# A change to a kernel

A Trainium2 kernel in raw Bass. Each change is traced through the code before it is run; then its result is given, and at the end why.

## The inputs

From the reference program:

~~~python
D_MODEL = 1024
BATCH = 1
SEQ = 256
DEPTH = 2
N_A_LAYERS = DEPTH // 2
N_B_LAYERS = DEPTH - N_A_LAYERS
PLE_DIM = 256
D_FF = 2816
EPS = 1e-6
N_SUBNORMS = 8
MLSTM_HEADS = 4
MLSTM_DV = D_MODEL // MLSTM_HEADS
MLSTM_DK = MLSTM_DV // 2
MLSTM_CHUNK = 128
MLSTM_QK_W = MLSTM_HEADS * MLSTM_DK
MLSTM_IN = 2 * MLSTM_QK_W + 2 * D_MODEL + 2 * MLSTM_HEADS
DIFF_HEAD_DIM = 64
DIFF_HEADS = D_MODEL // (2 * DIFF_HEAD_DIM)
Q_BLOCK = 128
DEPTH_2 = 1
D_CONV = D_MODEL
CONV_WIDTH = 3
N_HEADS = 16
HEAD_DIM = 64
D_ATTN = N_HEADS * HEAD_DIM
ATTN_PATTERNS = ((128, 1), (512, 4), (2048, 16))
QB = 128
IN_COLS = 4 * D_CONV + 4 * D_ATTN + 2 * D_MODEL
_drawn_inputs = setup_inputs
def setup_inputs(seed=0):
    out = dict(first_inputs(seed))
    for name, value in second_inputs(seed + 1).items():
        if name != "x":
            out[name + "_2"] = value
    return out
def setup_inputs(seed=0):
    import zlib
    import numpy as np
    out = dict(_drawn_inputs(seed))
    spreads = {}
    factors = {'norm_g_2': 8.0, 'b_merge_2': 42.401, 'final_g_2': 7.35, 'w_out_attn_2': 3.569}
    for name, (base, spread) in spreads.items():
        noise = np.random.default_rng([zlib.crc32(name.encode()), seed]).standard_normal(out[name].shape)
        drawn = base * np.exp(spread * noise) if base else spread * noise
        out[name] = jnp.asarray(drawn.astype(out[name].dtype))
    for name, factor in factors.items():
        out[name] = (out[name] * factor).astype(out[name].dtype)
    return out
~~~

## The kernel

This version passes the check below. Parts that the changes do not touch are left out, as marked.

~~~python
import math
from contextlib import ExitStack
import numpy as np
import concourse.bass as bass
from concourse import mybir
F32 = mybir.dt.float32
F32R = mybir.dt.float32r
BF16 = mybir.dt.bfloat16
I32 = mybir.dt.int32
ALU = mybir.AluOpType
ACT = mybir.ActivationFunctionType
AX = mybir.AxisListType.X
P = 128
TILES = 2
D = 1024
KT = D // P
# ... lines 17 to 19 left out
EPS = 1e-6
SLOT = 2048
# ... lines 22 to 27 stand in the diff
MH, MDK, MDV = 4, 128, 256
DH = 8
LAM0 = 0.8 - 0.6 * math.exp(-0.3)
AH, AD = 16, 64
LCOLS = 3 * P
FFN_SLOTS = 3 * NIT
_N = dict(F0=FFN_SLOTS, MI=12, MO=4, F1=FFN_SLOTS, P0=5, KV=8, F2=FFN_SLOTS, DQ=4, DO=4,
          F3=FFN_SLOTS, P1=5, HI=40, HC=4, HA=4, HO=4)
S = {}
_at = 0
for _k, _v in _N.items():
    S[_k] = _at
# ... lines 40 to 43 left out
PRE = dict(F0=0, MI=1, F1=2, P0=3, KV=4, F2=4, DQ=5, F3=6, P1=7, HI=8)
# ... lines 45 to 58 left out
class At:
    def __init__(self, s, turn=None):
        self.s, self.turn = s, turn
        self.raw, self.spl = s % NRAW, s % NSPL
    def plus(self, n):
        return At(self.s + n, self.turn)
    def count(self, n=0):
        return self.s + 1 + n if self.turn is None else self.turn * NSPL + (self.s + 1 + n)
    def raw_count(self):
        base = 32 * (self.s // NRAW + 1)
        return base if self.turn is None else self.turn * (32 * NSPL // NRAW) + base
# ... lines 70 to 77 left out
def program(nc, A, out):
    ctx = ExitStack()
    with ctx:
        def sb(name, shape, dt=F32):
            return ctx.enter_context(nc.sbuf_tensor(name, shape, dt))
        def sem(name):
            return ctx.enter_context(nc.semaphore(name))
        w_raw = sb("w_raw", [P, NRAW, SLOT])
        w_hi = sb("w_hi", [P, NSPL, SLOT], F32R)
        w_lo = sb("w_lo", [P, NSPL, SLOT], F32R)
        xT_hi = sb("xT_hi", [P, KT, TILES * P], F32R)
        xT_lo = sb("xT_lo", [P, KT, TILES * P], F32R)
# ... lines 90 to 94 left out
        squares = sb("squares", [P, D], BF16)
        ident = sb("ident", [P, P])
        causal = sb("causal", [P, LCOLS])
# ... lines 98 to 105 left out
        rstd = sb("rstd", [P, 20])
# ... lines 107 to 113 left out
        def area(at, *shape):
            n = int(np.prod(shape))
            assert at + n <= ARENA, (at, shape)
            v = arena[:, at:at + n]
            if len(shape) == 2:
                v = v.rearrange("p (a b) -> p a b", a=shape[0])
            if len(shape) == 3:
                v = v.rearrange("p (a b c) -> p a b c", a=shape[0], b=shape[1])
            return v
# ... lines 123 to 127 left out
        kT = area(11776, 8, 256)
        v_sh = area(9728, TILES, D)
# ... lines 130 to 138 stand in the diff
        dstat = area(9632, 2, 16)
        hstat = area(9664, 64)
# ... lines 141 to 151 left out
        at = 1024
# ... lines 153 to 178 left out
        rows2 = area(8320, P)
        iota_i = arena[:, 8448:8448 + LCOLS].bitcast(I32)
# ... lines 181 to 186 stand in the diff
        raw_landed = [sem(f"raw_landed{i}") for i in range(NRAW)]
        hi_ready = sem("hi_ready")
# ... lines 189 to 191 left out
        lo_ready = sem("lo_ready")
        tile0_used = sem("tile0_used")
        slot_used = sem("slot_used")
# ... lines 195 to 199 left out
        rstd_ready = sem("rstd_ready")
# ... lines 201 to 209 left out
        consts_ready = sem("consts_ready")
# ... lines 211 to 227 left out
        def pair(c, t):
            return (gu[:, t, :], acc[:, t, 0:512], acc[:, t, 512:1024])[c % 3]
        def x_count(n, t, half):
            return 4 * n + 2 * t + half + 1
# ... lines 232 to 240 stand in the diff
        m_gt_in_psum = sem("m_gt_in_psum")
        m_gt_ready = sem("m_gt_ready")
# ... lines 243 to 270 left out
        m_hsums = sem("m_hsums")
        m_y_ready = sem("m_y_ready")
# ... lines 273 to 278 stand in the diff
        d_scores = sem("d_scores")
        d_negmax = sem("d_negmax")
        d_exped = sem("d_exped")
        d_dif_ready = sem("d_dif_ready")
        d_dt_in_psum = sem("d_dt_in_psum")
        d_dt_ready = sem("d_dt_ready")
        d_o_in_psum = sem("d_o_in_psum")
        d_o_ready = sem("d_o_ready")
        d_y_ready = sem("d_y_ready")
# ... lines 288 to 309 left out
        def _(sp):
# ... lines 311 to 331 left out
            def ffn(name, w_in, w_out):
# ... lines 333 to 353 left out
                a = At(s0 + FFN_SLOTS - 4)
                up(NIT - 1, a, 0)
# ... lines 356 to 366 stand in the diff
                    load(slot, [(dst[:, 2 * k:2 * k + 2, :],
                                 src[:, 4 * j + 2 * k:4 * j + 2 * k + 2, col:col + 512]) for k in range(2)])
            def ple(name, w_proj, w_gate):
                slot = At(S[name])
                dst = w_raw[:, slot.raw, :].rearrange("p (f c) -> p f c", f=2)
                src = w_proj.rearrange("(f p) c -> p f c", p=P)
                load(slot, [(dst[:, f, :], src[:, f, :]) for f in range(2)])
                linear(S[name] + 1, w_gate, (0, 512))
            both = (0, 512)
            ffn("F0", A["w_ffn_in"][0, 0], A["w_ffn_out"][0, 0])
            linear(S["MI"], A["mlstm_w_in"][0], [512 * c for c in range(6)])
            linear(S["MO"], A["mlstm_w_out"][0], both)
            ffn("F1", A["w_ffn_in"][0, 1], A["w_ffn_out"][0, 1])
            ple("P0", A["w_ple_proj"][0], A["w_ple_gate"][0])
# ... lines 381 to 387 stand in the diff
            linear(S["HC"], A["w_out_conv_2"][0], both)
            linear(S["HA"], A["w_out_attn_2"][0], both)
            linear(S["HO"], A["w_o_2"][0], both)
# ... lines 391 to 395 left out
        def _(pool):
# ... lines 397 to 399 left out
            pool.memset(ident[:], 0.0).then_inc(consts_ready, 1)
            pool.memset(causal[:], 0.0).then_inc(consts_ready, 1)
            pool.memset(upto[:], 1.0).then_inc(consts_ready, 1)
            pool.memset(ones[:], 1.0).then_inc(consts_ready, 1)
            pool.memset(last_row[:], 0.0).then_inc(consts_ready, 1)
            pool.wait_ge(consts_ready, 5)
            pool.affine_select(out=ident[:], in_=ident[:], compare_op=ALU.not_equal, fill=1.0, base=0,
                               pattern=[[-1, P]], channel_multiplier=1).then_inc(consts_ready, 1)
            pool.affine_select(out=causal[:, 0:P], in_=causal[:, 0:P], compare_op=ALU.is_ge, fill=FAR, base=0,
                               pattern=[[-1, P]], channel_multiplier=1).then_inc(consts_ready, 1)
            pool.affine_select(out=causal[:, P:LCOLS], in_=causal[:, P:LCOLS], compare_op=ALU.is_ge, fill=FAR,
                               base=P, pattern=[[-1, 2 * P]], channel_multiplier=1).then_inc(consts_ready, 1)
            pool.affine_select(out=upto[:], in_=upto[:], compare_op=ALU.is_ge, fill=0.0, base=0,
# ... lines 413 to 422 stand in the diff
            with pool.Fori(0, TOTAL // NSPL - 1) as i:
                for j in range(NSPL):
                    subtract(At(NSPL + j, i))
# ... lines 426 to 428 left out
        def _(act):
            linked = [0]
            def link(ins):
                linked[0] += 1
                ins.then_inc(act_link, 1)
                act.wait_ge(act_link, linked[0])
            def round_hi(slot):
                act.wait_ge(raw_landed[slot.raw], slot.raw_count())
# ... lines 437 to 439 left out
            def ahead(slot):
                if slot.turn is not None or slot.s + AHEAD < TOTAL:
                    round_hi(slot.plus(AHEAD))
# ... lines 443 to 445 left out
            def sum_of(j, t, src):
                if sum_no(j, t):
                    act.wait_ge(sums_ready, sum_no(j, t))
                nc.scalar.activation(squares[:], src, ACT.Square,
                                     accum_out=ssq[:, 2 * j + t:2 * j + t + 1]).then_inc(sums_ready, 1)
# ... lines 451 to 457 left out
            def t_hi(q, t):
                for half in range(2):
                    u = 4 * T[q] + 2 * t + half
                    act.wait_ge(t_scaled, psum_units(u))
                    nc.scalar.copy(xT_hi[:, 4 * half:4 * half + 4, tok(t)],
                                   t_bank(q, t, half).rearrange("p (k c) -> p k c", k=4)
                                   ).then_inc(t_hi_ready, 1)
# ... lines 465 to 475 left out
            def acc_sum(name, last_slot):
                def post_sum(t):
                    act.wait_ge((tile0_used, slot_used)[t], last_slot + 1)
                    sum_of(2 * POST[name] + 1, t, acc[:, t, :])
                return post_sum
# ... lines 481 to 555 left out
            def out_linear(name, following):
                s0 = S[name]
                ahead(At(s0))
                ahead(At(s0 + 1))
                boundary(following, acc_sum(name, s0 + 3), lambda: ahead(At(s0 + 2)), lambda: ahead(At(s0 + 3)))
            def mlstm():
# ... lines 562 to 602 left out
                def head_sums(t):
                    act.wait_ge(m_h_ready, t + 1)
                    for h in range(MH):
                        ins = nc.scalar.activation(squares[:, MDV * h:MDV * h + MDV],
                                                   m_h[:, t, MDV * h:MDV * h + MDV], ACT.Square,
                                                   accum_out=m_hssq[:, 4 * t + h:4 * t + h + 1])
# ... lines 609 to 619 left out
                output_gate(5, 1)
                t_hi("MO", 1)
# ... lines 622 to 672 stand in the diff
                def r(t):
                    return rstd[:, 2 * m + t:2 * m + t + 1]
                def step(k):
# ... lines 676 to 784 left out
            act.dma_start(p_nat, A["p"][1, 0].rearrange("(t p) c -> p t c", p=P)).then_inc(p_landed, 16)
# ... lines 786 to 794 left out
            ahead(At(S["KV"] + 6))
            t_hi("F2", 0)
# ... lines 797 to 808 stand in the diff
            ffn("F3", "P1")
            act.wait_ge(x_ready, x_count(6, 1, 1))
            load_gain(A["norm_g"][1, 7])
# ... lines 812 to 814 left out
        def _(dve):
            linked = [0]
            def link(ins):
                linked[0] += 1
                ins.then_inc(dve_link, 1)
                dve.wait_ge(dve_link, linked[0])
            v = nc.vector
            def rsqrt_steps(sums, mean, z, tmp, inv_n):
# ... lines 823 to 839 left out
            def t_units(q, t, halves=(0, 1)):
                def scale(u):
# ... lines 842 to 850 left out
                def low(u):
# ... lines 852 to 854 left out
                    v.tensor_tensor(xT_lo[:, to[0], to[1]], t_bank(q, t, half).rearrange("p (k c) -> p k c", k=4),
                                    xT_hi[:, to[0], to[1]].bitcast(F32), ALU.subtract).then_inc(t_lo_ready, 1)
# ... lines 857 to 860 left out
            def pre_norm(name, t):
                m = PRE[name]
                norm_steps(2 * m, t)
# ... lines 864 to 870 stand in the diff
                    if before:
                        before(t)
                    else:
                        dve.wait_ge((tile0_used, slot_used)[t], last_slot + 1)
                    norm_steps(2 * n + 1, t)
                    i = 2 * (2 * n + 1) + t
                    for half in range(2):
                        cols = slice(512 * half, 512 * half + 512)
# ... lines 879 to 884 left out
                        v.scalar_tensor_tensor(x[:, t, cols], y, weight * ZS, x[:, t, cols],
                                               ALU.mult, ALU.add).then_inc(x_ready, 1)
                    if between and not t:
                        t_units(following, t, (0,))
# ... lines 889 to 895 stand in the diff
                    dve.wait_ge(rstd_ready, 2 * m + 2)
                def iteration(n, turn):
                    def turns(per, c):
                        return c if turn is None else turn * per + c
                    def hidden(t):
                        dve.wait_ge(silu_ready, turns(4, 2 * NIT * f + 2 * n + t + 1))
                        if n and t == 0:
                            dve.wait_ge(ht_in_psum, turns(2, ht_count(f, n - 1)))
                        v.scalar_tensor_tensor(hs[:, t, :], gu[:, t, CH:2 * CH], rstd[:, 2 * m + t:2 * m + t + 1],
                                               sg[:, t, :], ALU.mult, ALU.mult).then_inc(h_ready, 1)
                    hidden(0)
                    if n < NIT - 1:
                        hidden(1)
                        dve.wait_ge(ht_hi_ready, turns(2, ht_count(f, n)))
                        v.tensor_tensor(hT_lo[:], tb[:, 0, :].rearrange("p (k c) -> p k c", k=2),
                                        hT_hi[:].bitcast(F32), ALU.subtract).then_inc(ht_lo_ready, 1)
                        return
                    def hidden_lo(t):
                        dve.wait_ge(ht_hi_ready, ht_count(f, n, t))
                        v.tensor_tensor((hT_lo, xT_lo)[t][:, 0:2, tok(t)],
                                        tb[:, t, 0:2 * P].rearrange("p (k c) -> p k c", k=2),
                                        (hT_hi, xT_hi)[t][:, 0:2, tok(t)].bitcast(F32), ALU.subtract
# ... lines 918 to 924 stand in the diff
                    for d in (0, 1):
                        iteration(2 + d, i)
                iteration(NIT - 1, None)
            def p_lo(layer):
                dve.wait_ge(pt_hi_ready, layer + 1)
                v.tensor_tensor(pT_lo[:], (acc[:, 1, 0:512], tb[:, 1, :])[layer].rearrange("p (k c) -> p k c", k=2),
                                pT_hi[:].bitcast(F32), ALU.subtract).then_inc(pt_lo_ready, 1)
            def ple(name, layer, gain_no, following):
                def gated(t):
                    dve.wait_ge(gate_ready, 4 * layer + 2 * t + 2)
                    v.tensor_tensor(acc[:, t, :], acc[:, t, :], gate_sb[:, t, :], ALU.mult).then_inc(hb_ready, 1)
                    dve.wait_ge(hb_ready, 2 * layer + t + 1)
                boundary(name, gain_no, 1.0, None, following, before=gated)
            def mlstm():
# ... lines 939 to 1042 left out
                def gate_gain(c, t):
                    dve.wait_ge(m_o_gate, 2 * (c - 4) + t + 1)
                    cols = slice(512 * (c - 4), 512 * (c - 4) + 512)
# ... lines 1046 to 1049 left out
                for t in range(TILES):
# ... lines 1051 to 1053 left out
                    for h in range(MH):
                        if h == 2:
                            link(gate_gain(5, t))
                        cols = slice(MDV * h, MDV * h + MDV)
# ... lines 1058 to 1061 left out
                    if t == 0:
                        second_h()
# ... lines 1064 to 1134 stand in the diff
                dve.wait_ge(rstd_ready, 2 * m + 2)
                def r(t):
                    return rstd[:, 2 * m + t:2 * m + t + 1]
                def bank(c, t):
                    return acc[:, t, 512 * (c % 2):512 * (c % 2) + 512]
                def step(k):
                    h = k
                    if h < AH:
# ... lines 1143 to 1145 left out
                        s, st = h_sc[:, h % 2, :], h_mx[:, h % 2, :]
# ... lines 1147 to 1248 left out
                    dve.wait_ge((tile0_used, slot_used)[t], S["HA"] + 4)
# ... lines 1250 to 1254 left out
                    dve.wait_ge((tile0_used, slot_used)[t], S["HO"] + 4)
# ... lines 1256 to 1315 left out
                        dve.wait_ge((tile0_used, slot_used)[t], S["KV"] + 2 * c + 2)
# ... lines 1317 to 1327 left out
        def _(pe):
            mm = nc.tensor.matmul
            def has_t(q, t, half):
                pe.wait_ge(t_lo_ready, 4 * T[q] + 2 * t + half + 1)
# ... lines 1332 to 1351 left out
            def by_tile(s0, count, q, outs, amid):
                for t in range(TILES):
                    for i in range(count):
                        across_tile(At(s0 + i), i % 2, t, outs(i // 2, t), q if i < 2 else None)
                        if i == max(1, count - 2) and amid[t]:
                            amid[t]()
# ... lines 1358 to 1375 left out
            def t_units(q, t, src, wait, halves=(0, 1)):
                for half in halves:
                    u = 4 * T[q] + 2 * t + half
                    wait(half)
                    if u >= 2:
                        pe.wait_ge(t_lo_ready, u - 1)
                    for k in range(4):
                        ins = nc.tensor.transpose(t_bank(q, t, half)[:, tok(k)], src(4 * half + k), ident[:])
                    ins.then_inc(t_in_psum, 1)
            def t_of_x(name, t, halves=(0, 1)):
                n = PRE[name]
                def wait(half):
                    if n:
                        pe.wait_ge(x_ready, x_count(n - 1, t, half))
                    elif half == 0:
                        pe.wait_ge(x_landed[t], 16)
                t_units(name, t, lambda k: x[:, t, tok(k)], wait, halves)
# ... lines 1393 to 1463 left out
            def acc_outs(c, t):
                return acc[:, t, 512 * c:512 * c + 512]
# ... lines 1466 to 1487 left out
            def mlstm():
# ... lines 1489 to 1533 left out
                def scores(t):
                    pe.wait_ge(m_pl_ready, 3 + t)
                    for h in range(MH):
                        ins = mm(tb[:, t, tok(h)], m_qT[:, h, tok(t)], m_kT[:, h, tok(t)], start=True, stop=True)
                    ins.then_inc(m_scores_in_psum, 1)
# ... lines 1539 to 1588 left out
                def t_of_h(t):
                    t_units("MO", t, lambda k: m_h[:, t, tok(k)], lambda half: pe.wait_ge(m_y_ready, t + 1))
                chunk(5, {0: first_numerator, 1: second_numerator, 2: lambda: t_of_h(0)})
# ... lines 1592 to 1651 stand in the diff
                    h = k
                    if h < AH:
# ... lines 1654 to 1696 left out
                by_tile(s0, 4, "HI", acc_outs, (lambda: t_of_x("HI", 1), None))
# ... lines 1698 to 1725 left out
                by_tile(S["HA"], 4, "HA", acc_outs, (lambda: t_of_a(1), lambda: t_of_m(0)))
                by_tile(S["HO"], 4, "HO", gu_tb, (lambda: t_of_m(1), None))
# ... lines 1728 to 1757 left out
            by_tile(S["KV"], 4, "KV", pair, (lambda: t_of_x("KV", 1), None))
            pe.wait_ge(kv_copied, 3)
            by_tile(S["KV"] + 4, 4, None, lambda c, t: pair(c + 2, t), (turn_keys_and_p, t_of_x_again))
# ... lines 1761 to 1783 left out
~~~

## The check

Each version is built for the chip and then run in the instruction-level simulator with its race detector on. The run must end, and the outputs must be finite and agree with the reference within bounds. A version can fail by a data race, a semaphore race, a deadlock, NaN or inf, wrong values, a read of memory that it has not written, or a refusal by the build. The simulator fills memory that was never written with NaN and refuses most reads of bytes that still belong to an earlier tile.

## Change 1, to the kernel above

~~~diff
--- before.py
+++ after.py
@@ -22,6 +22,7 @@
 NRAW = 3
 NSPL = 6
 AHEAD = 4
+PART = 512
 FAR = -1.0e30
 MAGIC = 1597463007.0
 ZS = -1.0 / 8192.0
@@ -130,9 +131,9 @@
         kn = area(3072, TILES, D)
         qn = area(2048, TILES, D)
         qT = area(4096, 8, 256)
-        sc_ = area(6144, 2, 768)
-        dif = area(7680, 2, LCOLS)
-        difT = area(8448, 2, LCOLS)
+        o_sq = area(6144, 2, 512)
+        dif = area(7680, 2, 256)
+        difT = area(8448, 2, 256)
         lamv = area(9216, 256)
         lamp = area(9472, 8)
         subln = area(9500, 1)
@@ -181,6 +182,8 @@
         iand_i = arena[:, 8832:8832 + 2 * LCOLS].bitcast(I32)
         build = area(9600, 4, LCOLS)
         bg_bc = sb("bg_bc", [P, 8])
+        mask_bf = sb("mask_bf", [P, P], BF16)
+        ident_bf = sb("ident_bf", [P, P], BF16)
         acc = ctx.enter_context(nc.psum_tensor("acc", [P, TILES, D], F32))
         gu = ctx.enter_context(nc.psum_tensor("gu", [P, TILES, 512], F32))
         tb = ctx.enter_context(nc.psum_tensor("tb", [P, 2, 512], F32))
@@ -232,9 +235,17 @@
         def tok(t):
             return slice(t * P, (t + 1) * P)
         def t_bank(q, t, half):
-            if q in ("KV", "HI", "HA", "HO") or (q in ("P0", "P1") and t):
+            if q in ("KV", "HI", "HA", "HO", "DO") or (q in ("P0", "P1") and t):
                 return acc[:, t, 512 * half:512 * half + 512]
             return tb[:, half, :]
+        def d_step(i):
+            return (0, (2 * i, 2 * i + 1)) if i < 4 else (1, (i - 4,))
+        D_STEPS = 12
+        D_GROUP_AT = (1, 3, 7, 11)
+        d_lv = gu[:, 1, 0:128].rearrange("p (a d) -> p a d", a=2)
+        d_norm = tb[:, 1, 0:16]
+        def d_score(i, a, k, w):
+            return gu[:, i % 2, 256 * a + w * k:256 * a + w * k + w]
         def ht_count(f, n, t=0):
             return (NIT + 1) * f + n + 1 + t
         wg_split = sem("wg_split")
@@ -273,6 +284,8 @@
         d_landed = sem("d_landed")
         d_lam = sem("d_lam")
         d_lamexp = sem("d_lamexp")
+        d_lam_split = sem("d_lam_split")
+        d_mask_ready = sem("d_mask_ready")
         d_qn_ready = sem("d_qn_ready")
         d_pl_in_psum = sem("d_pl_in_psum")
         d_pl_ready = sem("d_pl_ready")
@@ -356,11 +369,9 @@
                 up(NIT - 1, a.plus(1), 1)
                 down(NIT - 2, a.plus(2))
                 down(NIT - 1, a.plus(3))
-            def linear(s0, w, cols, halves_first=False):
+            def linear(s0, w, cols):
                 src = w.rearrange("(k p) c -> p k c", p=P)
                 order = [(c, j) for c in cols for j in range(2)]
-                if halves_first:
-                    order = [(c, j) for j in range(2) for c in cols]
                 for i, (col, j) in enumerate(order):
                     slot = At(s0 + i)
                     dst = w_raw[:, slot.raw, :].rearrange("p (k c) -> p k c", k=4)
@@ -381,7 +392,7 @@
             linear(S["KV"], A["w_kv"], [512 * c for c in range(4)])
             ffn("F2", A["w_ffn_in"][1, 0], A["w_ffn_out"][1, 0])
             linear(S["DQ"], A["diff_w_q"][0], both)
-            linear(S["DO"], A["diff_w_out"][0], both, halves_first=True)
+            linear(S["DO"], A["diff_w_out"][0], both)
             ffn("F3", A["w_ffn_in"][1, 1], A["w_ffn_out"][1, 1])
             ple("P1", A["w_ple_proj"][1], A["w_ple_gate"][1])
             linear(S["HI"], A["w_in_2"][0], [512 * c for c in H_ORDER])
@@ -413,10 +424,16 @@
                                pattern=[[1, P]], channel_multiplier=-1).then_inc(consts_ready, 1)
             pool.affine_select(out=last_row[:], in_=last_row[:], compare_op=ALU.not_equal, fill=1.0,
                                base=-(P - 1), pattern=[[0, P]], channel_multiplier=1).then_inc(consts_ready, 1)
+            pool.wait_ge(consts_ready, 10)
+            pool.tensor_copy(mask_bf[:], causal[:, 0:P]).then_inc(d_mask_ready, 1)
+            pool.tensor_copy(ident_bf[:], ident[:]).then_inc(d_mask_ready, 1)
             def subtract(slot):
                 pool.wait_ge(hi_ready, slot.count())
-                pool.tensor_tensor(w_lo[:, slot.spl, :], w_raw[:, slot.raw, :],
-                                   w_hi[:, slot.spl, :].bitcast(F32), ALU.subtract).then_inc(lo_ready, 1)
+                for part in range(SLOT // PART):
+                    cols = slice(PART * part, PART * part + PART)
+                    ins = pool.tensor_tensor(w_lo[:, slot.spl, cols], w_raw[:, slot.raw, cols],
+                                             w_hi[:, slot.spl, cols].bitcast(F32), ALU.subtract)
+                ins.then_inc(lo_ready, 1)
             pool.wait_ge(lo_ready, 2)
             for s in range(2, NSPL):
                 subtract(At(s))
@@ -622,51 +639,81 @@
                 load_gain(A["norm_g"][0, 3])
                 out_linear("MO", "F1")
             def diff():
-                s0 = S["DQ"]
-                ahead(At(s0 + 1))
+                m, s0 = PRE["DQ"], S["DQ"]
+                def evacuate(t, half):
+                    act.wait_ge(rstd_ready, 2 * m + t + 1)
+                    act.wait_ge((tile0_used, slot_used)[t], s0 + 2 * half + 2)
+                    cols = slice(512 * half, 512 * half + 512)
+                    nc.scalar.activation(qn[:, t, cols], acc[:, t, cols], ACT.Copy,
+                                         scale=rstd[:, 2 * m + t:2 * m + t + 1]).then_inc(d_qn_ready, 1)
+                def turned_q(t, half):
+                    act.wait_ge(d_pl_in_psum, 2 * t + half + 1)
+                    nc.scalar.activation(qT[:, 4 * half:4 * half + 4, tok(t)],
+                                         acc[:, t, 512 * half:512 * half + 512].rearrange("p (k c) -> p k c", k=4),
+                                         ACT.Copy, scale=0.125).then_inc(d_pl_ready, 1)
+                def exps(i):
+                    t, hh = d_step(i)
+                    act.wait_ge(d_negmax, i + 1)
+                    st = dstat[:, i % 2, :]
+                    n = len(hh)
+                    w = 256 // n
+                    for a in range(2):
+                        for k in range(n):
+                            e = d_score(i, a, k, w)
+                            c = n * a + k
+                            ins = nc.scalar.activation(e, e, ACT.Exp, bias=st[:, c:c + 1],
+                                                       accum_out=st[:, 4 + c:5 + c])
+                    ins.then_inc(d_exped, 1)
+                def turned(i):
+                    act.wait_ge(d_dt_in_psum, i + 1)
+                    if i >= 2:
+                        act.wait_ge(d_o_in_psum, i - 1)
+                    nc.scalar.copy(difT[:, i % 2, :], tb[:, 0, 0:256]).then_inc(d_dt_ready, 1)
+                def squares_of(g):
+                    t, half = g // 2, g % 2
+                    act.wait_ge(d_o_in_psum, D_GROUP_AT[g] + 1)
+                    nc.scalar.activation(o_sq[:, half, :], acc[:, t, 512 * half:512 * half + 512], ACT.Square
+                                         ).then_inc(d_o_ready, 1)
+                evacuate(0, 0)
+                evacuate(0, 1)
                 act.wait_ge(d_lam, 1)
                 nc.scalar.activation(lamp[:, 2:4], lamp[:, 0:2], ACT.Exp).then_inc(d_lamexp, 1)
+                turned_q(0, 0)
+                turned_q(0, 1)
+                ahead(At(s0 + 1))
+                exps(0)
+                evacuate(1, 0)
+                exps(1)
+                turned(0)
                 ahead(At(s0 + 2))
-                for w in range(4):
-                    if w == 2:
-                        ahead(At(s0 + 3))
-                    act.wait_ge(d_pl_in_psum, w + 1)
-                    nc.scalar.copy(qT[:, 4 * (w % 2):4 * (w % 2) + 4, tok(w // 2)],
-                                   tb[:, w % 2, :].rearrange("p (k c) -> p k c", k=4)).then_inc(d_pl_ready, 1)
-                for step in range(DH + 3):
-                    h = step
-                    if h < DH:
-                        act.wait_ge(d_negmax, 4 * h + 4)
-                        for t in range(TILES):
-                            for a in range(2):
-                                e = sc_[:, h % 2, LCOLS * a + P * t:LCOLS * a + P * t + P * (t + 1)]
-                                i = 2 * t + a
-                                ins = nc.scalar.activation(e, e, ACT.Exp, scale=-1.0, bias=dstat[:, h % 2, 4 + i:5 + i],
-                                                           accum_out=dstat[:, h % 2, 8 + i:9 + i])
-                        ins.then_inc(d_exped, 1)
-                    h = step - 2
-                    if 0 <= h < DH:
-                        act.wait_ge(d_dt_in_psum, h + 1)
-                        if h >= 2:
-                            act.wait_ge(d_o_in_psum, h - 1)
-                        nc.scalar.copy(difT[:, h % 2, :], acc[:, 0, 512 * (h % 2):512 * (h % 2) + LCOLS]
-                                       ).then_inc(d_dt_ready, 1)
-                    h = step - 3
-                    if 0 <= h < DH:
-                        act.wait_ge(d_o_in_psum, h + 1)
-                        src = acc[:, 1, 512 * (h % 2):512 * (h % 2) + 2 * P].rearrange("p (t c) -> p t c", t=2)
-                        nc.scalar.copy(qn[:, :, tok(h)], src)
-                        if h:
-                            act.wait_ge(d_o_ready, h)
-                        for t in range(TILES):
-                            i = 8 * (h // 4) + 4 * t + h % 4
-                            ins = nc.scalar.activation(squares[:, tok(t)], src[:, t, :], ACT.Square,
-                                                       accum_out=hstat[:, i:i + 1])
-                        ins.then_inc(d_o_ready, 1)
-                act.wait_ge(d_o_ready, DH)
-                t_hi("DO", 0)
+                exps(2)
+                turned(1)
+                evacuate(1, 1)
+                exps(3)
+                squares_of(0)
+                turned_q(1, 0)
+                turned(2)
+                turned_q(1, 1)
+                turned(3)
+                ahead(At(s0 + 3))
+                squares_of(1)
+                for i in range(4, D_STEPS):
+                    exps(i)
+                    if i >= 6:
+                        turned(i - 2)
+                    if i == 5:
+                        t_hi("DO", 0)
+                    if i == 6:
+                        ahead(At(S["DO"]))
+                    if i == 9:
+                        squares_of(2)
+                turned(D_STEPS - 2)
+                turned(D_STEPS - 1)
+                squares_of(3)
+                ahead(At(S["DO"] + 1))
                 t_hi("DO", 1)
-                out_linear("DO", "F3")
+                s0 = S["DO"]
+                boundary("F3", acc_sum("DO", s0 + 3), lambda: ahead(At(s0 + 2)), lambda: ahead(At(s0 + 3)))
             def hybrid():
                 m, s0 = PRE["HI"], S["HI"]
                 act.wait_ge(rstd_ready, 2 * m + 2)
@@ -797,12 +844,12 @@
             ahead(At(S["KV"] + 7))
             t_hi("F2", 1)
             ahead(At(S["F2"]))
+            act.dma_start(lamv, A["diff_lambda"][0].rearrange("(o a) d -> o (a d)", o=1).broadcast_to([P, 256])
+                          ).then_inc(d_landed, 16)
+            act.dma_start(subln, A["diff_subln"].rearrange("o d -> d o")).then_inc(d_landed, 16)
             ffn("F2", "DQ")
             act.wait_ge(x_ready, x_count(4, 1, 1))
             load_gain(A["norm_g"][1, 3])
-            act.dma_start(lamv, A["diff_lambda"][0].rearrange("(o a) d -> o (a d)", o=1).broadcast_to([P, 256])
-                          ).then_inc(d_landed, 16)
-            act.dma_start(subln, A["diff_subln"].rearrange("o d -> d o")).then_inc(d_landed, 16)
             diff()
             act.wait_ge(x_ready, x_count(5, 1, 1))
             load_gain(A["norm_g"][1, 5])
@@ -864,7 +911,7 @@
                 i = 4 * m + t
                 v.tensor_scalar(rstd[:, 2 * m + t:2 * m + t + 1], zed[:, i:i + 1], ZS, None, ALU.mult
                                 ).then_inc(rstd_ready, 1)
-            def boundary(name, gain_no, weight, last_slot, following, before=None, between=None):
+            def boundary(name, gain_no, weight, last_slot, following, before=None, between=None, last_norm=True):
                 n = POST[name]
                 dve.wait_ge(gain_landed, 16 * gain_no)
                 for t in range(TILES):
@@ -889,7 +936,8 @@
                         t_units(following, t, (1,))
                     else:
                         t_units(following, t)
-                    pre_norm(following, t)
+                    if not t or last_norm:
+                        pre_norm(following, t)
             def ffn(name, gain_no, following):
                 f, m, s0 = FFN_NO[name], PRE[name], S[name]
                 if name != "F2":
@@ -918,7 +966,7 @@
                                         ).then_inc(ht_lo_ready, 1)
                     hidden_lo(0)
                     boundary(name, gain_no, 0.5, s0 + FFN_SLOTS - 1, following,
-                             between=(lambda: hidden(1), lambda: hidden_lo(1)))
+                             between=(lambda: hidden(1), lambda: hidden_lo(1)), last_norm=following != "DQ")
                 for n in range(2):
                     iteration(n, None)
                 with dve.Fori(0, (NIT - 3) // 2) as i:
@@ -1064,71 +1112,79 @@
                     t_units("MO", t)
                 boundary("MO", 3, 1.0, S["MO"] + 3, "F1")
             def diff():
-                m, s0 = PRE["DQ"], S["DQ"]
+                lam = lamv.rearrange("p (a u d) -> p a u d", a=2, u=2)
                 dve.wait_ge(d_landed, 32)
-                for a in range(2):
-                    link(v.tensor_tensor(lamv[:, 128 * a:128 * a + 64], lamv[:, 128 * a:128 * a + 64],
-                                         lamv[:, 128 * a + 64:128 * a + 128], ALU.mult))
-                v.tensor_reduce(lamp[:, 0:2], lamv.rearrange("p (a d) -> p a d", a=2)[:, :, 0:64], AX, ALU.add
-                                ).then_inc(d_lam, 1)
+                link(v.tensor_copy(d_lv, lam[:, :, 0, :]))
+                link(v.tensor_tensor(d_lv, d_lv, lam[:, :, 1, :], ALU.mult))
+                v.tensor_reduce(lamp[:, 0:2], d_lv, AX, ALU.add).then_inc(d_lam, 1)
+                pre_norm("DQ", 1)
                 dve.wait_ge(d_lamexp, 1)
-                link(v.tensor_tensor(lamp[:, 4:5], lamp[:, 3:4], lamp[:, 2:3], ALU.subtract))
-                link(v.tensor_scalar(lamp[:, 5:6], lamp[:, 4:5], -LAM0, None, ALU.add))
-                dve.wait_ge(rstd_ready, 2 * m + 2)
-                for t in range(TILES):
-                    dve.wait_ge((tile0_used, slot_used)[t], s0 + 4)
-                    for half in range(2):
-                        cols = slice(512 * half, 512 * half + 512)
-                        v.tensor_scalar(qn[:, t, cols], acc[:, t, cols], rstd[:, 2 * m + t:2 * m + t + 1], 0.125,
-                                        ALU.mult, ALU.mult).then_inc(d_qn_ready, 1)
-                for step in range(DH + 1):
-                    h = step
-                    if h < DH:
-                        dve.wait_ge(d_scores, h + 1)
-                        if h >= 2:
-                            dve.wait_ge(d_dif_ready, h - 1)
-                        s, st = sc_[:, h % 2, :], dstat[:, h % 2, :]
-                        for t in range(TILES):
-                            for a in range(2):
-                                cols = slice(P * t, P * t + P * (t + 1))
-                                i = 4 + 2 * t + a
-                                v.tensor_tensor_reduce(s[:, LCOLS * a + P * t:LCOLS * a + P * t + P * (t + 1)],
-                                                       (tb, gu)[a][:, h % 2, cols], causal[:, cols], -1.0, 3.0e38,
-                                                       ALU.add, ALU.min, st[:, i:i + 1]).then_inc(d_negmax, 1)
-                    h = step - 1
-                    if h >= 0:
-                        dve.wait_ge(d_exped, h + 1)
-                        s, st = sc_[:, h % 2, :], dstat[:, h % 2, :]
-                        link(v.reciprocal(st[:, 12:16], st[:, 8:12]))
-                        rr = st[:, 12:16].rearrange("p (t a) -> p t a", t=2)
-                        link(v.tensor_scalar(rr[:, :, 1:2], rr[:, :, 1:2], lamp[:, 5:6], None, ALU.mult))
-                        if h >= 2:
-                            dve.wait_ge(d_dt_in_psum, h - 1)
-                        d = dif[:, h % 2, :]
-                        v.tensor_scalar(d[:, 0:P], s[:, 0:P], st[:, 12:13], None, ALU.mult)
-                        link(v.tensor_scalar(d[:, P:LCOLS], s[:, P:LCOLS], st[:, 14:15], None, ALU.mult))
-                        v.scalar_tensor_tensor(d[:, 0:P], s[:, LCOLS:LCOLS + P], st[:, 13:14], d[:, 0:P],
-                                               ALU.mult, ALU.add)
-                        v.scalar_tensor_tensor(d[:, P:LCOLS], s[:, LCOLS + P:2 * LCOLS], st[:, 15:16], d[:, P:LCOLS],
-                                               ALU.mult, ALU.add).then_inc(d_dif_ready, 1)
-                def norms(g):
-                    dve.wait_ge(d_o_ready, 4 * g + 4)
-                    c = 8 * g
-                    rsqrt_steps(hstat[:, c:c + 8], hstat[:, 16 + c:24 + c], hstat[:, 32 + c:40 + c],
-                                hstat[:, 48 + c:56 + c], 1.0 / P)
-                def normed(g, t):
-                    c = 32 + 8 * g + 4 * t
-                    y = qn[:, t, 512 * g:512 * g + 512].rearrange("p (h c) -> p h c", h=4)
-                    return v.tensor_tensor(y, y, hstat[:, c:c + 4].unsqueeze(2).broadcast_to([P, 4, P]), ALU.mult)
-                norms(0)
-                normed(0, 0).then_inc(d_y_ready, 1)
-                t_units("DO", 0, (0,))
-                norms(1)
-                normed(1, 0).then_inc(d_y_ready, 1)
-                t_units("DO", 0, (1,))
-                normed(0, 1)
-                normed(1, 1).then_inc(d_y_ready, 1)
-                t_units("DO", 1)
+                link(v.tensor_scalar(lamp[:, 5:6], lamp[:, 3:4], lamp[:, 2:3], -LAM0, ALU.subtract, ALU.add))
+                def maxima(i):
+                    t, hh = d_step(i)
+                    dve.wait_ge(d_scores, i + 1)
+                    n = len(hh)
+                    v.tensor_reduce(dstat[:, i % 2, 0:2 * n], gu[:, i % 2, :].rearrange("p (k c) -> p k c", k=2 * n),
+                                    AX, ALU.max, negate=True).then_inc(d_negmax, 1)
+                def difference(i):
+                    t, hh = d_step(i)
+                    n = len(hh)
+                    w = 256 // n
+                    st = dstat[:, i % 2, :]
+                    dve.wait_ge(d_exped, i + 1)
+                    link(v.reciprocal(st[:, 8:8 + 2 * n], st[:, 4:4 + 2 * n]))
+                    if i >= 2:
+                        dve.wait_ge(d_dt_in_psum, i - 1)
+                    for k in range(n):
+                        cols = slice(w * k, w * k + w)
+                        ins = v.tensor_scalar(dif[:, i % 2, cols], d_score(i, 1, k, w), st[:, 8 + n + k:9 + n + k],
+                                              lamp[:, 5:6], ALU.mult, ALU.mult)
+                    link(ins)
+                    for k in range(n):
+                        cols = slice(w * k, w * k + w)
+                        ins = v.scalar_tensor_tensor(dif[:, i % 2, cols], d_score(i, 0, k, w), st[:, 8 + k:9 + k],
+                                                     dif[:, i % 2, cols], ALU.mult, ALU.add)
+                    ins.then_inc(d_dif_ready, 1)
+                def sums(g):
+                    half = g % 2
+                    dve.wait_ge(d_o_ready, g + 1)
+                    return v.tensor_reduce(hstat[:, 4 * g:4 * g + 4],
+                                           o_sq[:, half, :].rearrange("p (h c) -> p h c", h=4), AX, ALU.add)
+                def norms(t):
+                    c = slice(8 * t, 8 * t + 8)
+                    z, mean, tmp = hstat[:, 32 + 8 * t:40 + 8 * t], d_norm[:, 0:8], d_norm[:, 8:16]
+                    link(v.tensor_scalar(mean, hstat[:, c], 1.0 / P, EPS, ALU.mult, ALU.add))
+                    link(v.tensor_scalar(z.bitcast(I32), mean.bitcast(I32), -0.5, MAGIC, ALU.mult, ALU.add))
+                    for k in (3.0, 12.0, 768.0):
+                        link(v.tensor_tensor(tmp, mean, z, ALU.mult))
+                        link(v.tensor_tensor(tmp, tmp, z, ALU.mult))
+                        link(v.scalar_tensor_tensor(z, tmp, k, z, ALU.subtract, ALU.mult))
+                def normed(t, half):
+                    c = 32 + 8 * t + 4 * half
+                    cols = slice(512 * half, 512 * half + 512)
+                    v.tensor_tensor(qn[:, t, cols].rearrange("p (h c) -> p h c", h=4),
+                                    acc[:, t, cols].rearrange("p (h c) -> p h c", h=4),
+                                    hstat[:, c:c + 4].unsqueeze(2).broadcast_to([P, 4, P]), ALU.mult
+                                    ).then_inc(d_y_ready, 1)
+                def finish(t):
+                    link(sums(2 * t + 1))
+                    norms(t)
+                    normed(t, 0)
+                    normed(t, 1)
+                    t_units("DO", t)
+                for i in range(D_STEPS):
+                    maxima(i)
+                    if i not in (0, 4):
+                        difference(i - 1)
+                    if i == 3:
+                        difference(i)
+                        link(sums(0))
+                    if i == 5:
+                        finish(0)
+                    if i == 10:
+                        link(sums(2))
+                difference(D_STEPS - 1)
+                finish(1)
                 boundary("DO", 7, 1.0, S["DO"] + 3, "F3")
             def hybrid():
                 m, s0 = PRE["HI"], S["HI"]
@@ -1592,60 +1648,140 @@
                 pe.wait_ge(m_h_ready, 2)
                 by_tile(S["MO"], 4, "MO", acc_outs, (lambda: t_of_h(1), lambda: t_of_x("F1", 0)))
             def diff():
-                def turn_q(t):
-                    for w in (2 * t, 2 * t + 1):
-                        pe.wait_ge(d_qn_ready, w + 1)
-                        if t:
-                            pe.wait_ge(d_pl_ready, w - 1)
-                        for k in range(4):
-                            ins = nc.tensor.transpose(tb[:, w % 2, tok(k)], qn[:, t, tok(4 * (w % 2) + k)], ident[:])
-                        ins.then_inc(d_pl_in_psum, 1)
-                by_tile(S["DQ"], 4, "DQ", acc_outs, (lambda: t_of_x("DQ", 1), lambda: turn_q(0)))
-                turn_q(1)
-                pe.wait_ge(d_pl_ready, 4)
-                for step in range(DH + 3):
-                    h = step
-                    if h < DH:
-                        if h >= 2:
-                            pe.wait_ge(d_negmax, 4 * (h - 1))
-                        for t in range(TILES):
-                            for a in range(2):
-                                b = slice(64 * a, 64 * a + 64)
-                                o = (tb, gu)[a][:, h % 2, P * t:P * t + P * (t + 1)]
-                                ins = mm(o, qT[b, h, tok(t)], kT[b, h, 0:P * (t + 1)], start=True, stop=True)
-                        ins.then_inc(d_scores, 1)
-                    h = step - 2
-                    if 0 <= h < DH:
-                        pe.wait_ge(d_dif_ready, h + 1)
-                        if h >= 2:
-                            pe.wait_ge(d_dt_ready, h - 1)
-                        for i in range(3):
-                            ins = nc.tensor.transpose(acc[:, 0, 512 * (h % 2) + P * i:512 * (h % 2) + P * i + P],
-                                                      dif[:, h % 2, tok(i)], ident[:])
-                        ins.then_inc(d_dt_in_psum, 1)
-                    h = step - 3
-                    if 0 <= h < DH:
-                        pe.wait_ge(d_dt_ready, h + 1)
-                        if h >= 2:
-                            pe.wait_ge(d_o_ready, h - 1)
-                        o = acc[:, 1, 512 * (h % 2):512 * (h % 2) + 2 * P]
-                        mm(o[:, 0:P], difT[:, h % 2, 0:P], v_sh[:, 0, tok(h)], start=True, stop=True)
-                        mm(o[:, P:2 * P], difT[:, h % 2, P:2 * P], v_sh[:, 0, tok(h)], start=True, stop=False)
-                        mm(o[:, P:2 * P], difT[:, h % 2, 2 * P:3 * P], v_sh[:, 1, tok(h)], start=False, stop=True
-                           ).then_inc(d_o_in_psum, 1)
+                s0 = S["DQ"]
+                def half_slot(slot, half, part, t, out):
+                    pe.wait_ge(lo_ready, slot.count())
+                    if part == 0 and slot.s in (S["DQ"], S["DQ"] + 1):
+                        has_t("DQ", t, half)
+                    elif part == 0 and slot.s in (S["DO"], S["DO"] + 1):
+                        has_t("DO", t, half)
+                    for k in (2 * part, 2 * part + 1):
+                        wh = w_hi[:, slot.spl, 512 * k:512 * k + 512]
+                        wl = w_lo[:, slot.spl, 512 * k:512 * k + 512]
+                        xh, xl = xT_hi[:, 4 * half + k, tok(t)], xT_lo[:, 4 * half + k, tok(t)]
+                        mm(out, xh, wh, start=(half == 0 and k == 0), stop=False)
+                        mm(out, xh, wl, start=False, stop=False)
+                        last = mm(out, xl, wh, start=False, stop=(half == 1 and k == 3))
+                    if part == 1:
+                        last.then_inc((tile0_used, slot_used)[t], 1)
+                def q_part(i, part):
+                    half_slot(At(s0 + i), i % 2, part, 1, acc_outs(i // 2, 1))
+                def o_part(i, part):
+                    half_slot(At(S["DO"] + i), i % 2, part, 0, acc_outs(i // 2, 0))
+                def turn_q(t, half):
+                    pe.wait_ge(d_qn_ready, 2 * t + half + 1)
+                    for k in range(4):
+                        ins = nc.tensor.transpose(acc[:, t, 512 * half + P * k:512 * half + P * k + P],
+                                                  qn[:, t, tok(4 * half + k)], ident[:])
+                    ins.then_inc(d_pl_in_psum, 1)
+                def scores(i):
+                    t, hh = d_step(i)
+                    if i >= 2:
+                        pe.wait_ge(d_dif_ready, i - 1)
+                    if t == 0:
+                        pe.wait_ge(d_pl_ready, hh[1] // 4 + 1)
+                    else:
+                        pe.wait_ge(d_pl_ready, 3 + hh[0] // 4)
+                    n = len(hh)
+                    w = 256 // n
+                    for a in range(2):
+                        for k, h in enumerate(hh):
+                            b = slice(64 * a, 64 * a + 64)
+                            mm(d_score(i, a, k, w), qT[b, h, tok(t)], kT[b, h, 0:w], start=True, stop=False)
+                            o = d_score(i, a, k, w)[:, P * t:w]
+                            ins = mm(o, ident_bf[:], mask_bf[:], start=False, stop=True)
+                    ins.then_inc(d_scores, 1)
+                def turn(i):
+                    pe.wait_ge(d_dif_ready, i + 1)
+                    if i >= 1:
+                        pe.wait_ge(d_dt_ready, i)
+                    for k in range(2):
+                        ins = nc.tensor.transpose(tb[:, 0, tok(k)], dif[:, i % 2, tok(k)], ident[:])
+                    ins.then_inc(d_dt_in_psum, 1)
+                def values(i):
+                    t, hh = d_step(i)
+                    pe.wait_ge(d_dt_ready, i + 1)
+                    if t == 0:
+                        for k, h in enumerate(hh):
+                            ins = mm(acc[:, 0, tok(h)], difT[:, i % 2, tok(k)], v_sh[:, 0, tok(h)],
+                                     start=True, stop=True)
+                    else:
+                        mm(acc[:, 1, tok(hh[0])], difT[:, i % 2, 0:P], v_sh[:, 0, tok(hh[0])],
+                           start=True, stop=False)
+                        ins = mm(acc[:, 1, tok(hh[0])], difT[:, i % 2, P:2 * P], v_sh[:, 1, tok(hh[0])],
+                                 start=False, stop=True)
+                    ins.then_inc(d_o_in_psum, 1)
                 def t_of_o(t, halves=(0, 1)):
                     t_units("DO", t, lambda k: qn[:, t, tok(k)],
-                            lambda half: pe.wait_ge(d_y_ready, 3 if t else half + 1), halves)
-                t_of_o(0, (0,))
-                for t in range(TILES):
-                    for i in range(4):
-                        across_tile(At(S["DO"] + i), i // 2, t, acc_outs(i % 2, t), "DO" if i % 2 == 0 else None)
-                        if t == 0 and i == 0:
-                            t_of_o(0, (1,))
-                        if t == 0 and i == 2:
-                            t_of_o(1)
-                        if t == 1 and i == 2:
-                            t_of_x("F3", 0)
+                            lambda half: pe.wait_ge(d_y_ready, 2 * t + half + 1), halves)
+                for i in range(4):
+                    across_tile(At(s0 + i), i % 2, 0, acc_outs(i // 2, 0), "DQ" if i < 2 else None)
+                    if i == 2:
+                        t_of_x("DQ", 1)
+                q_part(0, 0)
+                turn_q(0, 0)
+                turn_q(0, 1)
+                q_part(0, 1)
+                pe.wait_ge(d_mask_ready, 2)
+                pe.wait_ge(d_lam, 1)
+                scores(0)
+                q_part(1, 0)
+                scores(1)
+                q_part(1, 1)
+                q_part(2, 0)
+                turn(0)
+                scores(2)
+                q_part(2, 1)
+                turn(1)
+                values(0)
+                scores(3)
+                values(1)
+                q_part(3, 0)
+                q_part(3, 1)
+                turn_q(1, 0)
+                turn(2)
+                turn_q(1, 1)
+                turn(3)
+                scores(4)
+                values(2)
+                values(3)
+                scores(5)
+                turn(4)
+                t_of_o(0)
+                scores(6)
+                values(4)
+                turn(5)
+                o_part(0, 0)
+                values(5)
+                scores(7)
+                turn(6)
+                o_part(0, 1)
+                values(6)
+                scores(8)
+                turn(7)
+                o_part(1, 0)
+                values(7)
+                scores(9)
+                turn(8)
+                o_part(1, 1)
+                values(8)
+                scores(10)
+                turn(9)
+                o_part(2, 0)
+                values(9)
+                scores(11)
+                turn(10)
+                values(10)
+                o_part(2, 1)
+                turn(11)
+                values(11)
+                o_part(3, 0)
+                o_part(3, 1)
+                t_of_o(1)
+                for i in range(4):
+                    across_tile(At(S["DO"] + i), i % 2, 1, acc_outs(i // 2, 1), "DO" if i < 2 else None)
+                    if i == 2:
+                        t_of_x("F3", 0)
             def hybrid():
                 s0 = S["HI"]
                 def step(k):
~~~

### Trace

1. The diff in order.
- `PART = 512`: Pool's `subtract` becomes four column pieces with one `lo_ready` increment on the last.
- Arena: `sc_` goes; `o_sq` at 6144 (2×512), `dif` and `difT` shrink to 2×256.
- New SBUF `mask_bf`, `ident_bf` (BF16), written by Pool under `d_mask_ready`.
- `t_bank` sends "DO" to `acc`. New views: `d_lv` in `gu[:,1]`, `d_norm` in `tb[:,1]`, `d_score` in `gu[:, i % 2]`. New semaphores `d_lam_split`, `d_mask_ready`.
- `linear` loses `halves_first`, so DO weights arrive (c,j) = c0j0, c0j1, c1j0, c1j1.
- Act `diff`: evacuations, `turned_q`, `exps`, `turned`, `squares_of` over 12 steps. The `lamv` and `subln` DMAs move before F2.
- DVE: `last_norm`; `diff` rewritten with `maxima`, `difference`, `sums`, `norms`, `finish`.
- PE: `diff` rewritten as a hand-laid schedule with `half_slot`, `scores`, `turn`, `values`.

2. Pool constants. `consts_ready` receives five memsets and five `affine_select`s, so `wait_ge(consts_ready, 10)` is met exactly. The two copies then raise `d_mask_ready` to 2, which PE awaits before `scores(0)`. Writers precede readers.

3. Split subtract. Is one increment on the fourth piece enough? Each Q7 core goes through the pieces in turn, and the last instruction completes only when all eight cores have finished it; each has then finished its share of the earlier pieces. The count stays one per slot.

4. DO slot order. `o_part(i)` uses half `i % 2` and output `i // 2`, which matches c0j0, c0j1, c1j0, c1j1. Tile 1's `across_tile` uses the same indices.

5. The mask product. `scores` opens a group with `start=True` on w columns, then adds `ident_bf.T @ mask_bf` with `start=False` on `[P*t:w]`: 0:128 for t=0, 128:256 for t=1. The Trainium skill's PSUM page says a first matmul clears the bits of the bank, so a group left open there would suffer. Each group here closes before the next opens, and its own columns still have their bits set. The a=0 products use rows 0–63 and the a=1 products rows 64–127 of the same bank; a full 128-row mask matmul stands between them, overlapping both row sets. No fault is shown.

6. Softmax indices. For n=2, w=128: `c = n*a+k` covers 0..3, maxima in `st[0:4]`, sums in `st[4:8]`, reciprocals in `st[8:12]`. The score offset 256a+wk equals w·c, matching the `maxima` rearrange. For n=1, c is 0 or 1. `negate=True` gives the bias −max, and 0.125 is applied in `turned_q`. `lamp[:,5]` is (l3−l2)−LAM0, as before.

7. Banks. `d_lv` in `gu[:,1]` is done at `d_lam` 1, which PE awaits before scores. `scores(i)` overwrites `gu[:, i % 2]` after `d_dif_ready` i−1. `turn_q(1,0)` overwrites `acc[:,1,0:512]` after `d_qn_ready` 3. `values(4)` writes there after `scores(4)` awaited `d_pl_ready` 3. `o_part(0,0)` follows `has_t("DO",0,0)`. `t_of_o(0)` follows `normed` through `d_y_ready`. These hold. The former tenant of `lamv`'s bytes during F2 is in left-out lines.

8. Does the hand-laid PE order agree with the Act and DVE orders? First trips: PE `scores(0)`, `scores(1)`, then `turn(0)` awaits `d_dif_ready` 1. DVE at i=1 runs `maxima(1)`, then `difference(0)`; Act `exps(0)` needs only `d_negmax` 1. Act `evacuate(1,0)` needs q_part(1,1), issued after `scores(1)` without a blocking wait. `values(0)` needs `d_dt_ready` 1, and Act's `turned(0)` stands before `exps(2)`. `values(1)` needs 2, from `turned(1)`, placed before `evacuate(1,1)` and `exps(3)`. All advance.

9. Middle trips. PE runs `turn(2)`, `turn_q(1,1)`, `turn(3)`, `scores(4)`, `values(2)`, `values(3)`, `scores(5)`. Act runs `turned(2)`, `turned_q(1,1)`, `turned(3)`, before its loop, so `d_dt_ready` reaches 4 and `values(3)` proceeds. `squares_of(1)` then has `d_o_in_psum` 4. Act i=4: `exps(4)`; i=5: `exps(5)`, then `t_hi("DO", 0)`. DVE i=5: `maxima(5)`, `difference(4)`, `finish(0)`; PE has `turn(4)` and `t_of_o(0)` ready for it. Then PE `scores(6)`, which needs `d_dif_ready` 5, available.

10. Steady part. Act's loop is `exps(i)` followed by `if i >= 6: turned(i - 2)`. So at i=6 it runs `exps(6)`, `turned(4)`; at i=7 it runs `exps(7)`, `turned(5)`. PE's list is `scores(6)`, `values(4)`, `turn(5)`, `o_part(0, 0)`, `values(5)`, `scores(7)`. `values(4)` awaits `d_dt_ready` 5, given by `turned(4)`, whose predecessor `exps(6)` needs `scores(6)`, already issued; this one goes through.

11. `values(5)` has `pe.wait_ge(d_dt_ready, i + 1)`, that is 6. Increments so far are `turned(0)` to `turned(4)`, five. The sixth is `turned(5)`, behind `exps(7)` on Act. `exps(7)` has `act.wait_ge(d_negmax, i + 1)`, that is 8. The eighth is DVE's `maxima(7)`, which has `dve.wait_ge(d_scores, i + 1)`, again 8. The eighth `d_scores` increment is on `scores(7)`, which PE issues only after `values(5)`.

12. Could another increment fill a count? `d_dt_ready` is raised only in `turned`, `d_negmax` only in `maxima`, `d_scores` only in `scores`, each once per step. Does `turned(5)` occur earlier anywhere? The explicit calls are 0 to 3, then the loop gives 4 to 9, and the tail gives 10 and 11. No. Each engine's waits block its own later stream, so PE at `values(5)`, Act at `exps(7)` and DVE at `maxima(7)` wait in a ring.

13. Remaining places, briefly. The same shape recurs at `values(6)` before `scores(8)` and onward. The weight-slot waits are no escape: `ahead(At(S["DO"]))` runs before i=7 and needs only q_part slots already used. `d_norm` in `tb[:,1]` has no PE writer until `t_of_x("F3", 0)`.

14. Weighing. The ring of step 11 depends on no timing and is met on every schedule, midway through the attention. Nothing traced before it shows a race or an illegal operand; the left-out lines could only add faults. The forecast is a hang: PE waiting for `d_dt_ready` 6, Act for `d_negmax` 8, DVE for `d_scores` 8.

Verdict before the run: it deadlocks (chance of passing: 3 in 100).

### Result

The version failed with a data race.

~~~text
PsumBankConflict: PSUM bank conflict (core 0): PE WRITE(gu) and the earlier PE WRITE(gu) both use PSUM bank 4, partitions 0-31, and nothing orders them: the earlier instruction is PE instruction #3515 and engine PE is only synchronized with PE instructions through #3502. PSUM collision: two Tensor Engine matmuls from different row tiles (stationary operands at SBUF partitions 0 and 64, tiling mode 64x128) write the same PSUM bank quadrant (partitions 0-127 and 0-127) without ordering. The PE array runs different row tiles of one tiling mode concurrently; on trn2 this is NRT error 1004 (PSUM_COLLISION) at 4 or more fp32 columns per matmul and silently wrong sums at 1-2 columns.
Prior Instruction I-7118 :  PE Matmult out=[dt.float32@gu_set+128:[[1024, 128], [1, 128]]] in=[dt.float32@arena_set+12032:[[13856, 64], [1, 128]], dt.float32@arena_set+4352:[[13856, 64], [1, 128]]] start_tensor_calc=True stop_tensor_calc=False tile_size=(64, 128) tile_position=(0, 0) 
Current Instruction I-7120 :  PE Matmult out=[dt.float32@gu_set+256:[[1024, 128], [1, 128]]] in=[dt.float32@arena_set+898560:[[13856, 64], [1, 128]], dt.float32@arena_set+890880:[[13856, 64], [1, 128]]] start_tensor_calc=True stop_tensor_calc=False tile_size=(64, 128) tile_position=(64, 0) 
~~~

## Trying a fix

Prior I-7118 writes gu+128 from 64 stationary rows at partition 0: scores(0), a=0, k=1. Current I-7120 writes gu+256 from partition 64: a=1, k=0. Both use bank 4, all partitions; PE is synchronized only through #3502, before #3515. The change put both sides into gu[:, i % 2]; formerly they used tb and gu. The mask product that step 5 relied on does not order the row tiles for the checker. A completion wait must part the sides in every step; d_lam_split is declared and unused, and tb[:, 0] and tb[:, 1] are taken. Behind this stands the ring of steps 10 to 13: values(5) wants d_dt_ready 6, but turned(5) follows exps(7), which needs scores(7) behind values(5). Act must therefore run turned(i - 1) after exps(i), from i = 5.

~~~diff
--- before.py
+++ after.py
@@ -700,6 +700,6 @@
                 for i in range(4, D_STEPS):
                     exps(i)
-                    if i >= 6:
-                        turned(i - 2)
+                    if i >= 5:
+                        turned(i - 1)
                     if i == 5:
                         t_hi("DO", 0)
@@ -708,5 +708,4 @@
                     if i == 9:
                         squares_of(2)
-                turned(D_STEPS - 2)
                 turned(D_STEPS - 1)
                 squares_of(3)
@@ -1691,4 +1690,7 @@
                             o = d_score(i, a, k, w)[:, P * t:w]
                             ins = mm(o, ident_bf[:], mask_bf[:], start=False, stop=True)
+                        if a == 0:
+                            ins.then_inc(d_lam_split, 1)
+                            pe.wait_ge(d_lam_split, i + 1)
                     ins.then_inc(d_scores, 1)
                 def turn(i):
~~~

Each step raises d_lam_split once, on the last a=0 mask product, and PE waits for i + 1 before a=1, so the row tiles are ordered. Reuse of a gu bank already waits on d_dif_ready. Act now issues turned(4) to turned(10) in the loop and turned(11) after it, twelve in all; turned(5) needs only turn(5), issued before values(5). Left: the left-out tenant of lamv's bytes, the partly masked groups of tile 1, and numerical bounds. Chance of passing: 77 in 100.

The patched version passed the check.

The run confirms the two edits together; the patched version was not run on a chip, and no run tested the reordering of `turned` alone. The wait on `d_lam_split` cures the conflict. It gives up any overlap between the a=0 and a=1 products of a step. No other printed place needs it. The forecast's "turned(5) needs only turn(5)" is false: it also waits for `d_o_in_psum` 4 and follows `exps(6)`.

## Why change 1 failed

The deciding rule is the message's, and the Trainium skill's PSUM page agrees: different row tiles may not write one PSUM bank at the same time, and software must order them. Before the change `(tb, gu)[a]` gave each row tile its own bank. The page measures error 1004 for pairs of row tiles; with a 128-row product between them the harm on a chip is unclear (not run).

The trace in hindsight. Step 5 reached the exact place and closed it wrongly: "a full 128-row mask matmul stands between them, overlapping both row sets. No fault is shown." It assumed that a full-row product between two row tiles orders them. The checker did not count it as order, the PSUM page puts the ordering on software, and `scores` had no semaphore wait between a=0 and a=1. The removed `(tb, gu)[a]` showed the separation being given up. Step 14's "Nothing traced before it shows a race" falls with it.

The ring of steps 10 to 12 recounts correctly and stands in the failing code, but that run stopped in `scores(0)`, so the hang was not run. The patched version lacks it: `turned(5)` now stands before `exps(7)`. Step 14 ranked this later fault first.

To carry over. When a change packs products of different row tiles (here K=64, from partitions 0 and 64) into one PSUM bank and quadrant, look for a completion wait between them; a full-row matmul issued between them did not count as one for this checker.
